# A change to a kernel

A Trainium2 kernel in Tile. Each change is traced through the code before it is run; then its result is given, and at the end why.

## The inputs

From the reference program:

~~~python
D_MODEL = 2048
BATCH = 1
SEQ = 256
DEPTH = 1
CHUNK = 64
Q_BLOCK = 128
D_CONV = D_MODEL // 2
CONV_GROUPS = 8
CONV_K = 3
QK_NOPE = 128
QK_ROPE = 64
V_HEAD = 128
MLA_HEADS = (D_MODEL // 2) // V_HEAD
D_ATTN_OUT = MLA_HEADS * V_HEAD
Q_LORA = D_MODEL // 4
KV_LORA = D_MODEL // 4
ROPE_THETA = 10000.0
D_MIX = D_CONV + D_ATTN_OUT
IN_SPLIT_SIZES = (D_CONV, D_CONV, D_CONV, Q_LORA, KV_LORA, QK_ROPE)
IN_COLS = sum(IN_SPLIT_SIZES)
PEER_HEADS = 8
PEER_N_KEYS = 128
PEER_N_EXPERTS = PEER_N_KEYS * PEER_N_KEYS
PEER_QDIM = 256
PEER_TOPK = 16
PEER_TOKEN_BLOCK = 128
N_MOD = 6
EPS = 1e-6
NEG_INF = -1e30
kernel_name = 'hybrid_conv_mla_peer_adaln_block'
_drawn_inputs = setup_inputs
def setup_inputs(seed: int = 0) -> dict:
    key = jax.random.key(seed)
    ks = jax.random.split(key, 20)
    f32 = jnp.float32
    nrm = lambda k, shape, s: jax.random.normal(k, shape, f32) * s
    gain = lambda k, shape: 1.0 + 0.02 * jax.random.normal(k, shape, f32)
    L = DEPTH
    return {
        'x': jax.random.normal(ks[0], (BATCH, SEQ, D_MODEL), f32),
        'c': jax.random.normal(ks[1], (BATCH, D_MODEL), f32),
        'w_ada': nrm(ks[2], (L, D_MODEL, N_MOD * D_MODEL), 0.5 * D_MODEL ** -0.5),
        'b_ada': nrm(ks[3], (L, N_MOD * D_MODEL), 0.02),
        'g_norm_mix': gain(ks[4], (L, D_MODEL)),
        'w_in': nrm(ks[5], (L, D_MODEL, IN_COLS), D_MODEL ** -0.5),
        'conv_w': nrm(ks[6], (L, CONV_K, D_CONV), CONV_K ** -0.5),
        'g_q_lat': gain(ks[7], (L, Q_LORA)),
        'w_uq': nrm(ks[8], (L, Q_LORA, MLA_HEADS * (QK_NOPE + QK_ROPE)), Q_LORA ** -0.5),
        'g_kv_lat': gain(ks[9], (L, KV_LORA)),
        'w_ukv': nrm(ks[10], (L, KV_LORA, MLA_HEADS * (QK_NOPE + V_HEAD)), KV_LORA ** -0.5),
        'g_out_conv': gain(ks[11], (L, D_CONV)),
        'g_out_attn': gain(ks[12], (L, D_ATTN_OUT)),
        'w_out': nrm(ks[13], (L, D_MIX, D_MODEL), D_MIX ** -0.5),
        'g_norm_ffn': gain(ks[14], (L, D_MODEL)),
        'peer_w_q': nrm(ks[15], (L, D_MODEL, PEER_HEADS * PEER_QDIM), D_MODEL ** -0.5),
        'peer_sub_keys': nrm(ks[16], (L, PEER_HEADS, 2, PEER_N_KEYS, PEER_QDIM // 2), (PEER_QDIM // 2) ** -0.5),
        'peer_u': nrm(ks[17], (L, PEER_N_EXPERTS, D_MODEL), D_MODEL ** -0.5),
        'peer_v': nrm(ks[18], (L, PEER_N_EXPERTS, D_MODEL), PEER_HEADS ** -0.5),
        'g_final': gain(ks[19], (D_MODEL,)),
    }
def setup_inputs(seed=0):
    import zlib
    import numpy as np
    out = dict(_drawn_inputs(seed))
    spreads = {}
    factors = {'g_norm_mix': 6.227,
     'g_q_lat': 8.0,
     'g_kv_lat': 8.0,
     'g_out_conv': 53.746,
     'g_out_attn': 21.419,
     'g_norm_ffn': 24.758,
     'g_final': 24.733}
    for name, (base, spread) in spreads.items():
        noise = np.random.default_rng([zlib.crc32(name.encode()), seed]).standard_normal(out[name].shape)
        drawn = base * np.exp(spread * noise) if base else spread * noise
        out[name] = __import__('jax').numpy.asarray(drawn.astype(out[name].dtype))
    for name, factor in factors.items():
        out[name] = (out[name] * factor).astype(out[name].dtype)
    return out
~~~

## The kernel

This version passes the check below. Parts that the changes do not touch are left out, as marked.

~~~python
from contextlib import ExitStack
import numpy as np
import concourse.bass as bass
import concourse.tile as tile
from concourse import mybir
from concourse._compat import with_exitstack
F32 = mybir.dt.float32
F32R = mybir.dt.float32r
BF = mybir.dt.bfloat16
U32 = mybir.dt.uint32
AF = mybir.ActivationFunctionType
ALU = mybir.AluOpType
AX = mybir.AxisListType
PSUM = bass.MemoryType.PSUM
DRAM = bass.MemoryType.DRAM
D = 2048
T = 256
NC_ = D // 128
EPS = 1e-6
NEG = -1e30
HEADS = 8
PHEADS = 8
TOPK = 16
NBLK = 128
UPART = 64
WRAW = 3
SIDE = 3.4
HP = 100
PACE = 0.86
ABLK = 8
TB = 16
VEC = {}
_off = 0
for _n, _w in (("c", 16), ("b_ada", 80), ("g_norm_mix", 16), ("g_norm_ffn", 16), ("conv_w", 24),
               ("g_q_lat", 4), ("g_kv_lat", 4), ("g_out_conv", 8), ("g_out_attn", 8)):
    VEC[_n] = _off
    _off += _w
NVEC = _off
@with_exitstack
def hybrid_block_kernel(
    ctx: ExitStack,
    tc: tile.TileContext,
    xT: bass.AP,
    vecs: bass.AP,
    w_ada: bass.AP,
    w_in: bass.AP,
    w_uq: bass.AP,
    w_ukv: bass.AP,
    w_out: bass.AP,
    w_q: bass.AP,
    keys: bass.AP,
    peer_u: bass.AP,
    peer_v: bass.AP,
    b_gtf: bass.AP,
    g_final: bass.AP,
    c_rope: bass.AP,
    c_mask: bass.AP,
    c_mats: bass.AP,
    out: bass.AP,
):
    nc = tc.nc
    V, S, PE = nc.vector, nc.scalar, nc.tensor
    cst = ctx.enter_context(tc.tile_pool(name="cst", bufs=1))
    wp = ctx.enter_context(tc.tile_pool(name="wp", bufs=2))
    psp = ctx.enter_context(tc.tile_pool(name="psp", bufs=8, space=PSUM))
    drp = ctx.enter_context(tc.tile_pool(name="drp", bufs=1, space=DRAM))
    gd = drp.tile([T // TB, 128, 128, TB], F32, name="gd")
    xd = drp.tile([2, 128, 2048], F32, name="xd")
    def ps_tile(name):
        return psp.tile([128, 512], F32, tag="ps", name=name)
    vec = cst.tile([128, NVEC], F32, name="vec")
    S.dma_start(vec, vecs)
    mats = cst.tile([128, 2, 128], F32, name="mats")
    S.dma_start(mats, c_mats)
    ident = mats[:, 0]
    perm = mats[:, 1]
    ones = cst.tile([128, 128], F32, name="ones")
    V.memset(ones, 1.0)
    iota = cst.tile([128, 128], F32, name="iota")
    nc.gpsimd.iota(iota, pattern=[[1, 128]], base=0, channel_multiplier=0,
                   allow_small_or_imprecise_dtypes=True)
    modc = cst.tile([128, 5, 16], F32, name="modc")
    cact = cst.tile([128, 16], F32, name="cact")
    def vcol(name, i):
        o = VEC[name] + i
        return vec[:, o:o + 1]
    def load_raw(src, name):
        raw = wp.tile([128, 2048], F32, tag="wraw", name=name, bufs=WRAW)
        nc.sync.dma_start(raw, src)
        return raw
    def load_split(src, name):
        raw = load_raw(src, "r" + name)
        hi = wp.tile([128, 2048], F32R, tag="whi", name="h" + name)
        S.activation(hi, raw, AF.Copy)
        lo = wp.tile([128, 2048], F32R, tag="wlo", name="l" + name)
        V.tensor_tensor(lo, raw, hi.bitcast(F32), ALU.subtract)
        return hi, lo
    def split_to(src, hi, lo):
        S.activation(hi, src, AF.Copy)
        V.tensor_tensor(lo, src, hi.bitcast(F32), ALU.subtract)
    def mm3(dst, w, rhs, ncx, woff=0, sets=None):
        whi, wlo = w
        rhi, rlo = rhs
        sets = sets or (tuple(range(ncx)),)
        for cs in sets:
            for c in cs:
                sl = slice((woff + c) * 128, (woff + c + 1) * 128)
                PE.matmul(dst, lhsT=whi[:, sl], rhs=rhi[:, c], start=(c == sets[0][0]), stop=False)
                PE.matmul(dst, lhsT=whi[:, sl], rhs=rlo[:, c], start=False, stop=False)
            for c in cs:
                sl = slice((woff + c) * 128, (woff + c + 1) * 128)
                PE.matmul(dst, lhsT=wlo[:, sl], rhs=rhi[:, c], start=False, stop=(c == sets[-1][-1]))
    def rstd_of(pool, tag, ss, n, shape, name, bufs):
        def mk(k):
            return pool.tile(shape, F32, tag=tag, name=f"{name}{k}", bufs=bufs)
        v = mk("v")
        V.tensor_scalar(v, ss, 1.0 / n, EPS, ALU.mult, ALU.add)
        r = mk("r")
        S.activation(r, v, AF.Sqrt)
        V.reciprocal(r, r)
        V.scalar_tensor_tensor(v, v, -0.5, r, ALU.mult, ALU.mult)
        V.tensor_tensor(v, v, r, ALU.mult)
        V.scalar_tensor_tensor(r, v, 1.5, r, ALU.add, ALU.mult)
        return r
    def ada_acc(acc, m, k):
        raw = load_raw(w_ada[m, k], f"ada{m}_{k}")
        if k == 0:
            V.tensor_scalar(acc, raw, cact[:, 0:1], None, ALU.mult)
        else:
            V.scalar_tensor_tensor(acc, raw, cact[:, k:k + 1], acc, ALU.mult, ALU.add)
    with tc.tile_pool(name="pre", bufs=1) as pre:
        def s2(name):
            return pre.tile([128, 512], F32, tag="s2", name=name, bufs=6)
        def t8(name, dt=F32, shape=(128, 8, 256)):
            return pre.tile(list(shape), dt, tag="t8", name=name, bufs=6)
        xt = pre.tile([128, 16, 256], F32, name="xt")
        for i in range(2):
            S.dma_start(xt[:, 8 * i:8 * i + 8], xT[:, 8 * i:8 * i + 8])
        rope_t = pre.tile([128, 2, 256], F32, name="rope_t")
        mask_t = pre.tile([128, 2, 512], F32, name="mask_t")
        ec = s2("ec")
        S.activation(ec[:, :16], vec[:, :16], AF.Exp, scale=-1.0)
        V.tensor_scalar(ec[:, :16], ec[:, :16], 1.0, None, ALU.add)
        V.reciprocal(ec[:, :16], ec[:, :16])
        V.tensor_tensor(cact, vec[:, :16], ec[:, :16], ALU.mult)
        pending = []
        def spawn(gen):
            pending.append(gen)
            step(gen)
        def step(gen):
            if next(gen, StopIteration) is StopIteration:
                pending.remove(gen)
        def tick():
            for gen in list(pending):
                step(gen)
        def drain():
            while pending:
                tick()
        def ada_finish(m, acc):
            p = ps_tile(f"adaps{m}")
            for j in range(16):
                PE.matmul(p[:, j:j + 1], lhsT=acc[:, j * 128:(j + 1) * 128], rhs=ones[:, 0:1],
                          start=True, stop=True)
            b = VEC["b_ada"] + 16 * m
            V.tensor_tensor(modc[:, m], p[:, :16], vec[:, b:b + 16], ALU.add)
            if m in (1, 4):
                g = VEC["g_norm_mix" if m == 1 else "g_norm_ffn"]
                V.scalar_tensor_tensor(modc[:, m], modc[:, m], 1.0, vec[:, g:g + 16], ALU.add, ALU.mult)
        def ada_stream(ms):
            for m in ms:
                acc = t8(f"acc{m}", shape=(128, 2048))
                for k in range(16):
                    ada_acc(acc, m, k)
                    if k == 15:
                        ada_finish(m, acc)
                    yield
        def small(name, n):
            return pre.tile([128, n], F32, tag="sm", name=name, bufs=6)
        def ss_cols(dst, sq, i):
            for tt in range(2):
                PE.matmul(dst[:, 2 * i + tt:2 * i + tt + 1], lhsT=sq[:, tt * 128:(tt + 1) * 128],
                          rhs=ones[:, 0:1], start=True, stop=True)
        def rstd_cols(ps, k, n, nm):
            v = small(nm + "v", 8)[:, :k]
            V.tensor_scalar(v, ps[:, :k], 1.0 / n, EPS, ALU.mult, ALU.add)
            r = small(nm + "r", 8)[:, :k]
            S.activation(r, v, AF.Sqrt)
            V.reciprocal(r, r)
            V.scalar_tensor_tensor(v, v, -0.5, r, ALU.mult, ALU.mult)
            V.tensor_tensor(v, v, r, ALU.mult)
            V.scalar_tensor_tensor(r, v, 1.5, r, ALU.add, ALU.mult)
            return r
        def rstd_bc(r, cols, nm):
            pb = ps_tile(nm)
            for i, c in enumerate(cols):
                PE.matmul(pb[:, i * 128:(i + 1) * 128], lhsT=r[:, c:c + 1].to_broadcast([128, 128]),
                          rhs=ident, start=True, stop=True)
            return pb
        def htile(name):
            return (cst.tile([128, 16, 256], F32R, tag="hhi", name=name + "hi"),
                    cst.tile([128, 16, 256], F32R, tag="hlo", name=name + "lo"))
        def shift_split(src, shift, hi, lo):
            S.activation(hi, src, AF.Identity, bias=shift)
            V.scalar_tensor_tensor(lo, src, shift, hi.bitcast(F32), ALU.add, ALU.subtract)
        for _ in ada_stream((1,)):
            pass
        sacc = s2("sacc")
        for c in range(16):
            sq = s2(f"xsq{c}")
            S.activation(sq[:, :256], xt[:, c], AF.Square)
            if c == 0:
                V.tensor_copy(sacc[:, :256], sq[:, :256])
            else:
                V.tensor_tensor(sacc[:, :256], sacc[:, :256], sq[:, :256], ALU.add)
        pss = ps_tile("xss")
        ss_cols(pss, sacc, 0)
        r0 = rstd_cols(pss, 2, D, "n0")
        rb0 = rstd_bc(r0, (0, 1), "n0b")
        xs = [t8(f"xs{i}") for i in range(2)]
        for c in range(16):
            V.scalar_tensor_tensor(xs[c // 8][:, c % 8], xt[:, c], modc[:, 1, c:c + 1], rb0[:, :256],
                                   ALU.mult, ALU.mult)
        nc.gpsimd.dma_start(rope_t, c_rope)
        nc.gpsimd.dma_start(mask_t, c_mask)
        for _ in ada_stream((0,)):
            pass
        h = htile("h")
        for c in range(16):
            shift_split(xs[c // 8][:, c % 8], modc[:, 0, c:c + 1], h[0][:, c], h[1][:, c])
        ada = ada_stream((2, 4, 3))
        pace = [0.0]
        def feed(x):
            tick()
            pace[0] += x
            while pace[0] >= 1.0:
                pace[0] -= 1.0
                next(ada, None)
        def proj(src, nt, rhs, nm, sets=None):
            w = load_split(src[nt], f"{nm}{nt}")
            p = ps_tile(f"p{nm}{nt}")
            mm3(p[:, :256], w, rhs, 16, sets=sets)
            feed(PACE)
            return p[:, :256]
        lat = t8("lat")
        lathi = t8("lathi", F32R)
        latlo = t8("latlo", F32R)
        krT = pre.tile([128, 256], F32, name="krT")
        kr2 = pre.tile([128, 2, 256], F32, name="kr2")
        V.memset(kr2, 0.0)
        qrT = pre.tile([128, 4, 256], F32, name="qrT")
        m32 = cst.tile([128, 16, 256], F32, tag="big16", name="m32")
        def lat_chain(which, gname):
            sl = slice(4 * which, 4 * which + 4)
            lsq = s2(f"lsq{which}")
            acc = s2(f"lacc{which}")
            for i in range(2):
                S.activation(lsq.rearrange("p (c t) -> p c t", c=2),
                             lat[:, 4 * which + 2 * i:4 * which + 2 * i + 2], AF.Square)
                if i == 0:
                    V.tensor_tensor(acc[:, :256], lsq[:, :256], lsq[:, 256:], ALU.add)
                else:
                    V.tensor_tensor(acc[:, 256:], lsq[:, :256], lsq[:, 256:], ALU.add)
            V.tensor_tensor(acc[:, :256], acc[:, :256], acc[:, 256:], ALU.add)
            pl = ps_tile(f"ssl{which}")
            ss_cols(pl, acc, 0)
            r = rstd_cols(pl, 2, 512, f"rl{which}")
            yield
            rb = rstd_bc(r, (0, 1), f"rlb{which}")[:, :256]
            for c in range(4):
                i = 4 * which + c
                V.scalar_tensor_tensor(lat[:, i], lat[:, i], vcol(gname, c), rb, ALU.mult, ALU.mult)
            split_to(lat[:, sl], lathi[:, sl], latlo[:, sl])
        def rope(dst, raw, nm, after=None):
            yield
            sw = ps_tile(nm + "sw")
            PE.matmul(sw[:, :256], lhsT=perm, rhs=raw, start=True, stop=True)
            t2 = s2(nm + "t2")
            V.tensor_tensor(t2[:, :256], sw[:, :256], rope_t[:, 1], ALU.mult)
            V.tensor_tensor(dst, raw, rope_t[:, 0], ALU.mult)
            V.tensor_tensor(dst, dst, t2[:, :256], ALU.add)
            if after is not None:
                after()
        def kr_place():
            for i in range(2):
                V.tensor_copy(kr2[64 * i:64 * i + 64, i], krT[64 * i:64 * i + 64])
        def group_norm(g0, ng, nm):
            sg = ps_tile(nm + "ss")
            for i in range(0, ng, 2):
                sq = s2(f"{nm}sq{i}")
                S.activation(sq.rearrange("p (c t) -> p c t", c=2), m32[:, g0 + i:g0 + i + 2], AF.Square)
                for j in range(2):
                    ss_cols(sg, sq[:, j * 256:(j + 1) * 256], i + j)
            r = rstd_cols(sg, 2 * ng, 128, nm)
            yield
            for i in range(0, ng, 2):
                pb = rstd_bc(r, range(2 * i, 2 * i + 4), f"{nm}b{i}")
                for j in range(2):
                    g = g0 + i + j
                    gcol = vcol("g_out_conv", g) if g < 8 else vcol("g_out_attn", g - 8)
                    V.scalar_tensor_tensor(m32[:, g], m32[:, g], gcol, pb[:, j * 256:(j + 1) * 256],
                                           ALU.mult, ALU.mult)
        def conv_group(g):
            nt = 9 + 3 * g
            pc = proj(w_in, nt + 1, h, "win")
            cs = s2(f"cs{g}")
            S.activation(cs[:, :256], pc, AF.Copy)
            ph = proj(w_in, nt + 2, h, "win")
            z = s2(f"z{g}")
            V.memset(z[:, 0:2], 0.0)
            V.tensor_tensor(z[:, 2:258], cs[:, :256], ph, ALU.mult)
            y = m32[:, g]
            V.tensor_scalar(y, z[:, 0:256], vcol("conv_w", g), None, ALU.mult)
            V.scalar_tensor_tensor(y, z[:, 1:257], vcol("conv_w", 8 + g), y, ALU.mult, ALU.add)
            V.scalar_tensor_tensor(y, z[:, 2:258], vcol("conv_w", 16 + g), y, ALU.mult, ALU.add)
            pb = proj(w_in, nt, h, "win")
            V.tensor_tensor(y, y, pb, ALU.mult)
        def uq_tile(j):
            w = load_split(w_uq[j], f"wuq{j}")
            for n2 in range(2):
                p = ps_tile(f"puq{j}_{n2}")
                pv = p.rearrange("p (n t) -> p n t", n=2)
                for i in range(2):
                    mm3(pv[:, i], w, (lathi[:, 0:4], latlo[:, 0:4]), 4, woff=(2 * n2 + i) * 4)
                i0 = 4 * j + 2 * n2
                if i0 < 8:
                    S.activation(qnT[:, i0:i0 + 2], pv, AF.Copy)
                else:
                    raw = s2(f"qraw{i0}")
                    S.activation(raw, p, AF.Copy)
                    for i in range(2):
                        spawn(rope(qrT[:, i0 - 8 + i], raw[:, i * 256:(i + 1) * 256], f"qr{i0 + i}"))
            feed(PACE)
        def uk_tile(j):
            w = load_split(w_ukv[j], f"wuk{j}")
            for n2 in range(2):
                p = ps_tile(f"puk{j}_{n2}")
                pv = p.rearrange("p (n t) -> p n t", n=2)
                for i in range(2):
                    mm3(pv[:, i], w, (lathi[:, 4:8], latlo[:, 4:8]), 4, woff=(2 * n2 + i) * 4)
                i0 = 4 * j + 2 * n2
                S.activation(knT[:, i0:i0 + 2], pv, AF.Copy)
            feed(PACE)
        def uv_tile(j):
            whi, wlo = load_split(w_ukv[2 + j], f"wuv{j}")
            for tt in range(2):
                p = ps_tile(f"puv{j}_{tt}")
                tsl = slice(tt * 128, (tt + 1) * 128)
                for c in range(4):
                    csl = slice(c * 512, (c + 1) * 512)
                    PE.matmul(p, lhsT=lathi[:, 4 + c, tsl], rhs=whi[:, csl], start=(c == 0), stop=False)
                    PE.matmul(p, lhsT=latlo[:, 4 + c, tsl], rhs=whi[:, csl], start=False, stop=False)
                for c in range(4):
                    csl = slice(c * 512, (c + 1) * 512)
                    PE.matmul(p, lhsT=lathi[:, 4 + c, tsl], rhs=wlo[:, csl], start=False, stop=(c == 3))
                S.activation(vt[:, tt, j * 512:(j + 1) * 512], p, AF.Copy)
            feed(PACE)
        ATT_SCALE = float(192 ** -0.5)
        def attend(qt, h0):
            nk = qt + 1
            kv = 128 * nk
            G = 4 // nk
            qs = slice(qt * 128, (qt + 1) * 128)
            nm = f"at{qt}_{h0}"
            p = ps_tile(nm + "s")
            for g in range(G):
                hh = h0 + g
                dst = p[:, g * kv:(g + 1) * kv]
                PE.matmul(dst, lhsT=qnT[:, hh, qs], rhs=knT[:, hh, :kv], start=True, stop=False)
                PE.matmul(dst, lhsT=qrT[:, hh // 2, qs], rhs=kr2[:, hh % 2, :kv],
                          start=False, stop=True)
            s = s2(nm + "sm")
            V.scalar_tensor_tensor(s, p, ATT_SCALE, mask_t[:, qt], ALU.mult, ALU.add)
            st = pre.tile([128, 3, 4], F32, tag="st", name=nm + "st", bufs=3)
            sv = s.rearrange("p (g k) -> p g k", g=G)
            V.tensor_reduce(st[:, 0, :G], sv, AX.X, ALU.max, negate=True)
            for g in range(G):
                S.activation(sv[:, g], sv[:, g], AF.Exp, bias=st[:, 0, g:g + 1],
                             accum_out=st[:, 1, g:g + 1])
            V.reciprocal(st[:, 2, :G], st[:, 1, :G])
            V.tensor_tensor(sv, sv, st[:, 2, :G].unsqueeze(2).to_broadcast([128, G, kv]), ALU.mult)
            yield
            yield
            pt = ps_tile(nm + "pt")
            for i in range(4):
                PE.transpose(pt[:, i * 128:(i + 1) * 128], s[:, i * 128:(i + 1) * 128], ident)
            ptT = s2(nm + "ptT")
            S.activation(ptT, pt, AF.Copy)
            yield
            po = ps_tile(nm + "po")
            for g in range(G):
                hh = h0 + g
                for kt in range(nk):
                    i = g * nk + kt
                    PE.matmul(po[:, g * 128:(g + 1) * 128], lhsT=vt[:, kt, hh * 128:(hh + 1) * 128],
                              rhs=ptT[:, i * 128:(i + 1) * 128], start=(kt == 0), stop=(kt == nk - 1))
            S.activation(m32[:, 8 + h0:8 + h0 + G, qs],
                         po[:, :G * 128].rearrange("p (g t) -> p g t", g=G), AF.Copy)
        for which, gname in ((0, "g_q_lat"), (1, "g_kv_lat")):
            for c in range(4):
                i = 4 * which + c
                p = proj(w_in, i, h, "win")
                S.activation(lat[:, i], p, AF.Copy)
            spawn(lat_chain(which, gname))
        p = proj(w_in, 8, h, "win")
        kraw = s2("kraw")
        S.activation(kraw[:, :256], p, AF.Copy)
        spawn(rope(krT, kraw[:, :256], "kr", kr_place))
        conv_group(0)
        qnT = t8("qnT")
        knT = t8("knT")
        vt = pre.tile([128, 2, 1024], F32, tag="t8", name="vt", bufs=6)
        for j in (2, 0, 1):
            uq_tile(j)
        for j in range(2):
            uk_tile(j)
        for j in range(2):
            uv_tile(j)
        units = {1: (0, 0), 2: (1, 0), 3: (1, 2), 4: (0, 4), 5: (1, 4), 6: (1, 6)}
        for g in range(1, 8):
            if g in units:
                spawn(attend(*units[g]))
            if g == 7:
                spawn(group_norm(4, 2, "cn1"))
            conv_group(g)
            if g == 3:
                spawn(group_norm(0, 4, "cn0"))
            if g == 4:
                spawn(group_norm(8, 4, "an0"))
            if g == 6:
                tick()
                spawn(group_norm(12, 4, "an1"))
        drain()
        mg = htile("mg")
        for c in (0, 2, 8, 10, 12, 14, 4):
            split_to(m32[:, c:c + 2], mg[0][:, c:c + 2], mg[1][:, c:c + 2])
        spawn(group_norm(6, 2, "cn2"))
        sets = ((0, 1, 2, 3, 8, 9, 10, 11, 12, 13, 14, 15, 4, 5), (6, 7))
        xs1 = [t8(f"xs1_{i}") for i in range(2)]
        x1 = cst.tile([128, 2, 2048], F32, tag="big16", name="x1")
        sacc1 = s2("sacc1")
        def wout_evict(dt, p):
            V.scalar_tensor_tensor(xt[:, dt], p, modc[:, 2, dt:dt + 1], xt[:, dt], ALU.mult, ALU.add)
            sq = s2(f"x1sq{dt}")
            S.activation(sq[:, :256], xt[:, dt], AF.Square)
            if dt == 0:
                V.tensor_copy(sacc1[:, :256], sq[:, :256])
            else:
                V.tensor_tensor(sacc1[:, :256], sacc1[:, :256], sq[:, :256], ALU.add)
        def wout_scale(dt):
            V.tensor_scalar(xs1[dt // 8][:, dt % 8], xt[:, dt], modc[:, 4, dt:dt + 1], None, ALU.mult)
        ws = [load_split(w_out[dt], f"wout{dt}") for dt in range(2)]
        pw = [ps_tile(f"pwout{dt}") for dt in range(2)]
        for k in range(2):
            for dt in range(2):
                whi, wlo = ws[dt]
                for c in sets[k]:
                    sl = slice(c * 128, (c + 1) * 128)
                    PE.matmul(pw[dt][:, :256], lhsT=whi[:, sl], rhs=mg[0][:, c],
                              start=(k == 0 and c == sets[0][0]), stop=False)
                    PE.matmul(pw[dt][:, :256], lhsT=whi[:, sl], rhs=mg[1][:, c], start=False, stop=False)
                for c in sets[k]:
                    sl = slice(c * 128, (c + 1) * 128)
                    PE.matmul(pw[dt][:, :256], lhsT=wlo[:, sl], rhs=mg[0][:, c], start=False,
                              stop=(k == 1 and c == sets[1][-1]))
            if k == 0:
                drain()
                split_to(m32[:, 6:8], mg[0][:, 6:8], mg[1][:, 6:8])
                feed(2 * PACE)
        for dt in range(2):
            wout_evict(dt, pw[dt][:, :256])
        for dt in range(2, 16):
            p = proj(w_out, dt, mg, "wout")
            wout_evict(dt, p)
            if dt >= 8:
                wout_scale(2 * (dt - 8))
                wout_scale(2 * (dt - 8) + 1)
        for _ in ada:
            pass
        h2 = htile("h2")
        pss1 = ps_tile("x1ss")
        ss_cols(pss1, sacc1, 0)
        rb1 = rstd_bc(rstd_cols(pss1, 2, D, "n1"), (0, 1), "n1b")
        for c in range(0, 16, 2):
            xv = xs1[c // 8][:, c % 8:c % 8 + 2]
            V.tensor_tensor(xv, xv, rb1[:, :256].unsqueeze(1).to_broadcast([128, 2, 256]), ALU.mult)
            for j in range(2):
                shift_split(xv[:, j], modc[:, 3, c + j:c + j + 1], h2[0][:, c + j], h2[1][:, c + j])
        for tt in range(2):
            for d4 in range(4):
                p = ps_tile(f"x1p{tt}_{d4}")
                for j in range(4):
                    PE.transpose(p[:, j * 128:(j + 1) * 128],
                                 xt[:, 4 * d4 + j, tt * 128:(tt + 1) * 128], ident)
                S.activation(x1[:, tt, d4 * 512:(d4 + 1) * 512], p, AF.Copy)
            S.dma_start(xd[tt], x1[:, tt])
    ap_ = ctx.enter_context(tc.tile_pool(name="ap", bufs=1))
    gp = ctx.enter_context(tc.tile_pool(name="gp", bufs=2))
    sp = ctx.enter_context(tc.tile_pool(name="sp", bufs=1))
    def a8(name, shape=(128, 8, 256)):
        return ap_.tile(list(shape), F32, tag="A", name=name, bufs=UPART // ABLK)
    def g8(name, shape):
        return gp.tile(list(shape), F32, tag="G", name=name)
# ... lines 503 to 511 left out
    def m1(name, dt=F32):
        return sp.tile([128, 256], dt, tag="m1", name=name, bufs=4)
    def e2(name):
        return sp.tile([128, 512], F32, tag="e2", name=name, bufs=4)
    def top16(dv, di, s_, tmp):
        V.max(dv[:, 0:8], s_)
        V.max_index(di[:, 0:8], dv[:, 0:8], s_)
        V.match_replace(tmp, dv[:, 0:8], s_, -3.0e38)
        V.max(dv[:, 8:16], tmp)
        V.max_index(di[:, 8:16], dv[:, 8:16], tmp)
    def key_scores(q4):
        for tt in range(2):
            ps = ps_tile(f"psc{q4}_{tt}")
            for j in range(4):
                hp = 4 * q4 + j
                PE.matmul(ps[:, j * 128:(j + 1) * 128],
                          lhsT=qT[hp // 8][:, hp % 8, tt * 128:(tt + 1) * 128], rhs=keyT[:, hp],
                          start=True, stop=True)
            S.activation(sc[tt][:, 4 * q4:4 * q4 + 4].rearrange("p a b -> p (a b)"), ps, AF.Copy)
    def key_topk(q4):
        for tt in range(2):
            for hp in range(4 * q4, 4 * q4 + 4):
                top16(svs[tt][:, hp], sis[tt][:, hp], sc[tt][:, hp], e2(f"tmp{tt}_{hp}")[:, :128])
    for nt in range(16):
# ... lines 536 to 545 left out
    def oh_make(tt, q):
        ohs = []
        for j in range(2):
            oh = e2(f"oh{tt}_{q}_{j}").rearrange("p (j a i) -> p j a i", j=2, a=2)
            for jj in range(2):
                t = tt * 128 + q * 4 + 2 * j + jj
                V.tensor_scalar(oh[:, jj, 0], iota, i2T[:, t:t + 1], None, ALU.is_equal)
                V.tensor_scalar(oh[:, jj, 1], iota, i1T[:, t:t + 1], gT[:, t:t + 1],
                                ALU.is_equal, ALU.mult)
            ohs.append(oh)
        return ohs
# ... lines 557 to 570 left out
    def side_steps():
# ... lines 572 to 576 left out
        for tt in range(2):
            V.tensor_copy(sifs[tt], sis[tt])
            tk = sp.tile([128, 2048], F32, tag="tk", name=f"tk{tt}")
# ... lines 580 to 631 left out
        yield 0.1
    def gtf_steps(acc):
        for k in range(16):
            ada_acc(acc, 5, k)
            yield
    def gtf_finish(acc):
        bt = g8("bt", (128, 2048))
        nc.gpsimd.dma_start(bt, b_gtf.partition_broadcast(128))
        for j in range(4):
            p = ps_tile(f"gtfp{j}")
            sl = slice(j * 512, (j + 1) * 512)
            PE.matmul(p, lhsT=ones, rhs=acc[:, sl], start=True, stop=True)
            V.tensor_tensor(acc[:, sl], p, bt[:, sl], ALU.add)
# ... lines 645 to 647 left out
    for part in range(nparts):
# ... lines 649 to 667 left out
        if part == 0:
            for _ in side:
                pass
            gtf = sp.tile([128, 2048], F32, tag="tk", name="gtf")
# ... lines 672 to 711 left out
        if not last:
            oacc = cst.tile([128, 2, 2048], F32, tag="big16", name="oacc")
        for tt in range(2):
# ... lines 715 to 725 left out
            if last:
                fs = sp.tile([128, 4], F32, tag="fs", name=f"fs{tt}", bufs=2)
# ... lines 728 to 731 left out
                fsum = sp.tile([128, 1], F32, tag="fsum", name=f"fsum{tt}", bufs=2)
# ... lines 733 to 738 left out
def _col(a):
    a = np.asarray(a).reshape(-1, 128)
    return np.ascontiguousarray(a.T)
def _lhs_tiles(w):
    k, n = w.shape
    return np.ascontiguousarray(w.reshape(k // 128, 128, n // 128, 128).transpose(2, 1, 0, 3)).reshape(
        n // 128, 128, k)
def _consts():
    f = np.float32
    inv = (f(1.0) / (f(10000.0) ** (np.arange(0, 64, 2, dtype=f) / f(64)))).astype(f)
    ang = (np.arange(T, dtype=f)[:, None] * inv[None, :]).astype(f)
    cos, sin = np.cos(ang).T, np.sin(ang).T
    rope = np.empty((128, 2, T), f)
    rope[:, 0] = np.tile(cos, (4, 1))
    rope[:, 1] = np.concatenate([-sin, sin, -sin, sin], 0)
    mask = np.zeros((128, 2, 512), f)
    q = np.arange(128)
    m0 = np.where((np.arange(128)[None] // 64) <= (q[:, None] // 64), f(0), f(NEG))
    m1 = np.where((np.arange(256)[None] // 64) <= ((q[:, None] + 128) // 64), f(0), f(NEG))
    mask[:, 0] = np.tile(m0, (1, 4))
    mask[:, 1] = np.tile(m1, (1, 2))
    mats = np.zeros((128, 2, 128), f)
    mats[:, 0] = np.eye(128, dtype=f)
    pm = np.zeros((128, 128), f)
    for p in range(128):
        pm[p ^ 32, p] = 1.0
    mats[:, 1] = pm
    return rope, mask, mats
def kernel(**inputs):
    import concourse.bacc as _bacc
    import concourse.tile as _tile
    from concourse import mybir as _mybir
    from concourse.bass_utils import run_bass_kernel_spmd as _run
    a = {k: np.asarray(v) for k, v in inputs.items()}
    D2 = D // 2
    xT = np.ascontiguousarray(a["x"].reshape(T, 16, 128).transpose(2, 1, 0))
    vecs = np.concatenate([_col(a["c"]), _col(a["b_ada"][0][:5 * D]), _col(a["g_norm_mix"]),
                           _col(a["g_norm_ffn"]), _col(a["conv_w"]), _col(a["g_q_lat"]),
                           _col(a["g_kv_lat"]), _col(a["g_out_conv"]), _col(a["g_out_attn"])], 1)
    w_ada = np.ascontiguousarray(a["w_ada"][0].reshape(16, 128, 6, D).transpose(2, 0, 1, 3))
    w_in = a["w_in"][0]
    o = 3 * D2
    conv = w_in[:, :o].reshape(D, 3, 8, 128).transpose(0, 2, 1, 3).reshape(D, o)
    kr = w_in[:, o + 1024:]
    w_in = _lhs_tiles(np.concatenate([w_in[:, o:o + 1024], kr, kr, conv], 1))
    uq = a["w_uq"][0].reshape(512, 8, 192)
    uq = np.concatenate([uq[:, :, :128].reshape(512, 1024), uq[:, :, 128:].reshape(512, 512)], 1)
    uq = _lhs_tiles(uq).reshape(3, 4, 128, 512).transpose(0, 2, 1, 3).reshape(3, 128, 2048)
    ukv = a["w_ukv"][0].reshape(512, 8, 2, 128)
    uk = _lhs_tiles(ukv[:, :, 0].reshape(512, 1024)).reshape(2, 4, 128, 512).transpose(0, 2, 1, 3)
    uv = ukv[:, :, 1].reshape(4, 128, 2, 512).transpose(2, 1, 0, 3)
    ukv = np.concatenate([uk.reshape(2, 128, 2048), uv.reshape(2, 128, 2048)], 0)
    w_out = _lhs_tiles(a["w_out"][0])
    w_q = _lhs_tiles(a["peer_w_q"][0])
    keys = a["peer_sub_keys"][0].reshape(16, 128, 128).transpose(2, 0, 1)
    pu = a["peer_u"][0].reshape(128, 128, 16, 128).transpose(0, 3, 2, 1).reshape(128, 128, 2048)
    pv = a["peer_v"][0].reshape(128, 128, 2048)
    rope, mask, mats = _consts()
    named = [("xT", xT), ("vecs", vecs), ("w_ada", w_ada), ("w_in", w_in), ("w_uq", uq), ("w_ukv", ukv),
             ("w_out", w_out), ("w_q", w_q), ("keys", keys), ("peer_u", pu), ("peer_v", pv),
             ("b_gtf", a["b_ada"][0][5 * D:]), ("g_final", a["g_final"]),
             ("c_rope", rope), ("c_mask", mask), ("c_mats", mats)]
    nc = _bacc.Bacc("TRN2", target_bir_lowering=False, num_devices=1)
    arrays, args = {}, []
    for name, arr in named:
        arr = np.ascontiguousarray(arr)
        arrays[f"in_{name}_dram"] = arr
        args.append(nc.dram_tensor(f"in_{name}_dram", arr.shape, _mybir.dt.from_np(arr.dtype),
                                   kind="ExternalInput").ap())
    args.append(nc.dram_tensor("out_0_dram", (T, D), _mybir.dt.from_np(np.dtype("float32")),
# ... lines 809 to 811 left out
    r = _run(nc, [arrays], core_ids=[0])
    return r.results[0]["out_0_dram"].reshape(1, T, D)
~~~

## The check

Each version is built for the chip and then run in the instruction-level simulator with its race detector on. The run must end, and the outputs must be finite and agree with the reference within bounds. A version can fail by a data race, a semaphore race, a deadlock, NaN or inf, wrong values, a read of memory that it has not written, or a refusal by the build. The simulator fills memory that was never written with NaN and refuses most reads of bytes that still belong to an earlier tile. Tile gives a tile its slot at its first write; tiles of one tag take their slots in the order in which the code first writes them, while other ready work may be reordered; a deadlock over slots is found when the kernel is built.

## Change 1, to the kernel above

~~~diff
--- before.py
+++ after.py
@@ -26,7 +26,7 @@
 WRAW = 3
 SIDE = 3.4
 HP = 100
-PACE = 0.86
+PACE = 1.1
 ABLK = 8
 TB = 16
 VEC = {}
@@ -43,7 +43,9 @@
     xT: bass.AP,
     vecs: bass.AP,
     w_ada: bass.AP,
+    w_ada01: bass.AP,
     w_in: bass.AP,
+    w_in0: bass.AP,
     w_uq: bass.AP,
     w_ukv: bass.AP,
     w_out: bass.AP,
@@ -79,6 +81,9 @@
     iota = cst.tile([128, 128], F32, name="iota")
     nc.gpsimd.iota(iota, pattern=[[1, 128]], base=0, channel_multiplier=0,
                    allow_small_or_imprecise_dtypes=True)
+    zsel = cst.tile([128, 31], F32, name="zsel")
+    V.memset(zsel, 0.0)
+    V.memset(zsel[:, 15:16], 1.0)
     modc = cst.tile([128, 5, 16], F32, name="modc")
     cact = cst.tile([128, 16], F32, name="cact")
     def vcol(name, i):
@@ -123,7 +128,7 @@
         V.scalar_tensor_tensor(r, v, 1.5, r, ALU.add, ALU.mult)
         return r
     def ada_acc(acc, m, k):
-        raw = load_raw(w_ada[m, k], f"ada{m}_{k}")
+        raw = load_raw(w_ada[m - 2, k], f"ada{m}_{k}")
         if k == 0:
             V.tensor_scalar(acc, raw, cact[:, 0:1], None, ALU.mult)
         else:
@@ -159,20 +164,28 @@
         def ada_finish(m, acc):
             p = ps_tile(f"adaps{m}")
             for j in range(16):
-                PE.matmul(p[:, j:j + 1], lhsT=acc[:, j * 128:(j + 1) * 128], rhs=ones[:, 0:1],
-                          start=True, stop=True)
-            b = VEC["b_ada"] + 16 * m
-            V.tensor_tensor(modc[:, m], p[:, :16], vec[:, b:b + 16], ALU.add)
+                PE.matmul(p[:16, :128], lhsT=zsel[:, 15 - j:31 - j], rhs=acc[:, j * 128:(j + 1) * 128],
+                          start=(j == 0), stop=(j == 15))
+            row = s2(f"adarow{m}")
+            V.tensor_copy(row[:16, :128], p[:16, :128])
+            yield
+            PE.transpose(p[:, 256:272], row[:16, :128], ident[:16, :16])
+            ada_cols(m, 0, p[:, 256:272])
+        def ada_cols(m, c0, src):
+            n = src.shape[-1]
+            b = VEC["b_ada"] + 16 * m + c0
+            dst = modc[:, m, c0:c0 + n]
+            V.tensor_tensor(dst, src, vec[:, b:b + n], ALU.add)
             if m in (1, 4):
-                g = VEC["g_norm_mix" if m == 1 else "g_norm_ffn"]
-                V.scalar_tensor_tensor(modc[:, m], modc[:, m], 1.0, vec[:, g:g + 16], ALU.add, ALU.mult)
+                g = VEC["g_norm_mix" if m == 1 else "g_norm_ffn"] + c0
+                V.scalar_tensor_tensor(dst, dst, 1.0, vec[:, g:g + n], ALU.add, ALU.mult)
         def ada_stream(ms):
             for m in ms:
                 acc = t8(f"acc{m}", shape=(128, 2048))
                 for k in range(16):
                     ada_acc(acc, m, k)
                     if k == 15:
-                        ada_finish(m, acc)
+                        spawn(ada_finish(m, acc))
                     yield
         def small(name, n):
             return pre.tile([128, n], F32, tag="sm", name=name, bufs=6)
@@ -202,8 +215,8 @@
         def shift_split(src, shift, hi, lo):
             S.activation(hi, src, AF.Identity, bias=shift)
             V.scalar_tensor_tensor(lo, src, shift, hi.bitcast(F32), ALU.add, ALU.subtract)
-        for _ in ada_stream((1,)):
-            pass
+        nc.gpsimd.dma_start(rope_t, c_rope)
+        nc.gpsimd.dma_start(mask_t, c_mask)
         sacc = s2("sacc")
         for c in range(16):
             sq = s2(f"xsq{c}")
@@ -214,19 +227,56 @@
                 V.tensor_tensor(sacc[:, :256], sacc[:, :256], sq[:, :256], ALU.add)
         pss = ps_tile("xss")
         ss_cols(pss, sacc, 0)
-        r0 = rstd_cols(pss, 2, D, "n0")
-        rb0 = rstd_bc(r0, (0, 1), "n0b")
-        xs = [t8(f"xs{i}") for i in range(2)]
-        for c in range(16):
-            V.scalar_tensor_tensor(xs[c // 8][:, c % 8], xt[:, c], modc[:, 1, c:c + 1], rb0[:, :256],
-                                   ALU.mult, ALU.mult)
-        nc.gpsimd.dma_start(rope_t, c_rope)
-        nc.gpsimd.dma_start(mask_t, c_mask)
-        for _ in ada_stream((0,)):
-            pass
+        rb0 = rstd_bc(rstd_cols(pss, 2, D, "n0"), (0, 1), "n0b")
+        r0 = pre.tile([128, 256], F32, name="r0")
+        V.tensor_copy(r0, rb0[:, :256])
         h = htile("h")
-        for c in range(16):
-            shift_split(xs[c // 8][:, c % 8], modc[:, 0, c:c + 1], h[0][:, c], h[1][:, c])
+        NG0 = w_in0.shape[0]
+        pin = [ps_tile(f"pin{i}") for i in range(2 * NG0)]
+        for q in range(4):
+            for m in (1, 0):
+                acc = s2(f"acc{m}_{q}")
+                for kg in range(4):
+                    raw = t8(f"ada{m}_{q}_{kg}", shape=(128, 4, 512))
+                    nc.sync.dma_start(raw.rearrange("p a b -> p (a b)"), w_ada01[q, 1 - m, kg])
+                    for j in range(4):
+                        k = 4 * kg + j
+                        if k == 0:
+                            V.tensor_scalar(acc, raw[:, j], cact[:, 0:1], None, ALU.mult)
+                        else:
+                            V.scalar_tensor_tensor(acc, raw[:, j], cact[:, k:k + 1], acc, ALU.mult, ALU.add)
+                p = ps_tile(f"adaps{m}_{q}")
+                for j in range(4):
+                    PE.matmul(p[:, j:j + 1], lhsT=acc[:, j * 128:(j + 1) * 128], rhs=ones[:, 0:1],
+                              start=True, stop=True)
+                ada_cols(m, 4 * q, p[:, :4])
+                if m == 1:
+                    xs = s2(f"xs{q}a"), s2(f"xs{q}b")
+                    xsv = [x_.rearrange("p (c t) -> p c t", c=2) for x_ in xs]
+                    for j in range(4):
+                        c = 4 * q + j
+                        V.scalar_tensor_tensor(xsv[j // 2][:, j % 2], xt[:, c], modc[:, 1, c:c + 1], r0,
+                                               ALU.mult, ALU.mult)
+            w0 = [load_split(w_in0[g, q], f"win0_{g}_{q}") for g in range(1)]
+            for j in range(4):
+                c = 4 * q + j
+                shift_split(xsv[j // 2][:, j % 2], modc[:, 0, c:c + 1], h[0][:, c], h[1][:, c])
+            for g in range(NG0):
+                whi, wlo = w0[g] if g < len(w0) else load_split(w_in0[g, q], f"win0_{g}_{q}")
+                for n in range(4):
+                    dst = pin[2 * g + n // 2][:, (n % 2) * 256:(n % 2) * 256 + 256]
+                    for j in range(4):
+                        c = 4 * q + j
+                        sl = slice((4 * n + j) * 128, (4 * n + j + 1) * 128)
+                        PE.matmul(dst, lhsT=whi[:, sl], rhs=h[0][:, c],
+                                  start=(c == 0 and n % 2 == 0), stop=False, skip_group_check=True)
+                        PE.matmul(dst, lhsT=whi[:, sl], rhs=h[1][:, c], start=False, stop=False,
+                                  skip_group_check=True)
+                    for j in range(4):
+                        c = 4 * q + j
+                        sl = slice((4 * n + j) * 128, (4 * n + j + 1) * 128)
+                        PE.matmul(dst, lhsT=wlo[:, sl], rhs=h[0][:, c], start=False, stop=(c == 15),
+                                  skip_group_check=True)
         ada = ada_stream((2, 4, 3))
         pace = [0.0]
         def feed(x):
@@ -299,12 +349,18 @@
                     gcol = vcol("g_out_conv", g) if g < 8 else vcol("g_out_attn", g - 8)
                     V.scalar_tensor_tensor(m32[:, g], m32[:, g], gcol, pb[:, j * 256:(j + 1) * 256],
                                            ALU.mult, ALU.mult)
-        def conv_group(g):
-            nt = 9 + 3 * g
-            pc = proj(w_in, nt + 1, h, "win")
+        agenda = {}
+        tiles_done = [0]
+        def wtile(nt):
+            for gen in agenda.pop(tiles_done[0], ()):
+                spawn(gen())
+            tiles_done[0] += 1
+            return proj(w_in, nt, h, "win")
+        def conv_group(g, ps=None):
+            nt = 3 * g - 3
             cs = s2(f"cs{g}")
-            S.activation(cs[:, :256], pc, AF.Copy)
-            ph = proj(w_in, nt + 2, h, "win")
+            S.activation(cs[:, :256], ps[1] if ps else wtile(nt + 1), AF.Copy)
+            ph = ps[2] if ps else wtile(nt + 2)
             z = s2(f"z{g}")
             V.memset(z[:, 0:2], 0.0)
             V.tensor_tensor(z[:, 2:258], cs[:, :256], ph, ALU.mult)
@@ -312,8 +368,7 @@
             V.tensor_scalar(y, z[:, 0:256], vcol("conv_w", g), None, ALU.mult)
             V.scalar_tensor_tensor(y, z[:, 1:257], vcol("conv_w", 8 + g), y, ALU.mult, ALU.add)
             V.scalar_tensor_tensor(y, z[:, 2:258], vcol("conv_w", 16 + g), y, ALU.mult, ALU.add)
-            pb = proj(w_in, nt, h, "win")
-            V.tensor_tensor(y, y, pb, ALU.mult)
+            V.tensor_tensor(y, y, ps[0] if ps else wtile(nt), ALU.mult)
         def uq_tile(j):
             w = load_split(w_uq[j], f"wuq{j}")
             for n2 in range(2):
@@ -395,17 +450,19 @@
                               rhs=ptT[:, i * 128:(i + 1) * 128], start=(kt == 0), stop=(kt == nk - 1))
             S.activation(m32[:, 8 + h0:8 + h0 + G, qs],
                          po[:, :G * 128].rearrange("p (g t) -> p g t", g=G), AF.Copy)
+        def pin_nt(i):
+            return pin[i // 2][:, (i % 2) * 256:(i % 2) * 256 + 256]
         for which, gname in ((0, "g_q_lat"), (1, "g_kv_lat")):
-            for c in range(4):
-                i = 4 * which + c
-                p = proj(w_in, i, h, "win")
-                S.activation(lat[:, i], p, AF.Copy)
+            for c in range(2):
+                i = 4 * which + 2 * c
+                S.activation(lat[:, i:i + 2], pin[i // 2].rearrange("p (c t) -> p c t", c=2), AF.Copy)
             spawn(lat_chain(which, gname))
-        p = proj(w_in, 8, h, "win")
         kraw = s2("kraw")
-        S.activation(kraw[:, :256], p, AF.Copy)
+        S.activation(kraw[:, :256], pin_nt(8), AF.Copy)
         spawn(rope(krT, kraw[:, :256], "kr", kr_place))
-        conv_group(0)
+        conv_group(0, [pin_nt(9 + i) for i in range(3)])
+        conv_group(1)
+        drain()
         qnT = t8("qnT")
         knT = t8("knT")
         vt = pre.tile([128, 2, 1024], F32, tag="t8", name="vt", bufs=6)
@@ -415,20 +472,21 @@
             uk_tile(j)
         for j in range(2):
             uv_tile(j)
-        units = {1: (0, 0), 2: (1, 0), 3: (1, 2), 4: (0, 4), 5: (1, 4), 6: (1, 6)}
-        for g in range(1, 8):
-            if g in units:
-                spawn(attend(*units[g]))
-            if g == 7:
-                spawn(group_norm(4, 2, "cn1"))
+        drain()
+        agenda.update({
+            3: [lambda: attend(0, 0)],
+            5: [lambda: attend(1, 0)],
+            7: [lambda: attend(1, 2)],
+            9: [lambda: attend(0, 4)],
+            10: [lambda: group_norm(0, 4, "cn0")],
+            11: [lambda: attend(1, 4)],
+            12: [lambda: group_norm(8, 4, "an0")],
+            13: [lambda: attend(1, 6)],
+            16: [lambda: group_norm(4, 2, "cn1")],
+            18: [lambda: group_norm(12, 4, "an1")],
+        })
+        for g in range(2, 8):
             conv_group(g)
-            if g == 3:
-                spawn(group_norm(0, 4, "cn0"))
-            if g == 4:
-                spawn(group_norm(8, 4, "an0"))
-            if g == 6:
-                tick()
-                spawn(group_norm(12, 4, "an1"))
         drain()
         mg = htile("mg")
         for c in (0, 2, 8, 10, 12, 14, 4):
@@ -476,6 +534,7 @@
                 wout_scale(2 * (dt - 8) + 1)
         for _ in ada:
             pass
+        drain()
         h2 = htile("h2")
         pss1 = ps_tile("x1ss")
         ss_cols(pss1, sacc1, 0)
@@ -775,12 +834,17 @@
     vecs = np.concatenate([_col(a["c"]), _col(a["b_ada"][0][:5 * D]), _col(a["g_norm_mix"]),
                            _col(a["g_norm_ffn"]), _col(a["conv_w"]), _col(a["g_q_lat"]),
                            _col(a["g_kv_lat"]), _col(a["g_out_conv"]), _col(a["g_out_attn"])], 1)
-    w_ada = np.ascontiguousarray(a["w_ada"][0].reshape(16, 128, 6, D).transpose(2, 0, 1, 3))
+    w_ada = a["w_ada"][0].reshape(16, 128, 6, D)
+    ada01 = w_ada[:, :, 1::-1].reshape(4, 4, 128, 2, 4, 512).transpose(4, 3, 0, 2, 1, 5)
+    ada01 = np.ascontiguousarray(ada01).reshape(4, 2, 4, 128, 2048)
+    w_ada = w_ada[:, :, 2:].transpose(2, 0, 1, 3)
     w_in = a["w_in"][0]
     o = 3 * D2
     conv = w_in[:, :o].reshape(D, 3, 8, 128).transpose(0, 2, 1, 3).reshape(D, o)
     kr = w_in[:, o + 1024:]
     w_in = _lhs_tiles(np.concatenate([w_in[:, o:o + 1024], kr, kr, conv], 1))
+    w_in0 = w_in[:12].reshape(3, 4, 128, 4, 512).transpose(0, 3, 2, 1, 4).reshape(3, 4, 128, 2048)
+    w_in = w_in[12:]
     uq = a["w_uq"][0].reshape(512, 8, 192)
     uq = np.concatenate([uq[:, :, :128].reshape(512, 1024), uq[:, :, 128:].reshape(512, 512)], 1)
     uq = _lhs_tiles(uq).reshape(3, 4, 128, 512).transpose(0, 2, 1, 3).reshape(3, 128, 2048)
@@ -794,7 +858,7 @@
     pu = a["peer_u"][0].reshape(128, 128, 16, 128).transpose(0, 3, 2, 1).reshape(128, 128, 2048)
     pv = a["peer_v"][0].reshape(128, 128, 2048)
     rope, mask, mats = _consts()
-    named = [("xT", xT), ("vecs", vecs), ("w_ada", w_ada), ("w_in", w_in), ("w_uq", uq), ("w_ukv", ukv),
+    named = [("xT", xT), ("vecs", vecs), ("w_ada", w_ada), ("w_ada01", ada01), ("w_in", w_in), ("w_in0", w_in0), ("w_uq", uq), ("w_ukv", ukv),
              ("w_out", w_out), ("w_q", w_q), ("keys", keys), ("peer_u", pu), ("peer_v", pv),
              ("b_gtf", a["b_ada"][0][5 * D:]), ("g_final", a["g_final"]),
              ("c_rope", rope), ("c_mask", mask), ("c_mats", mats)]
~~~

### Trace

1. The hunks in order.
 - `PACE` goes from 0.86 to 1.1.
 - There are two new arguments, `w_ada01` and `w_in0`. `zsel` [128,31] is new in `cst`.
 - `ada_acc` indexes `w_ada[m - 2, k]`.
 - `ada_finish` becomes a generator: one accumulated [16,128] product, a row in tag `s2`, then a transpose into columns 256:272 of the same bank. `ada_cols` is split out.
 - The opening is rewritten: `r0` in SBUF, six `pin` banks, and a loop over four column quarters using `t8` for raw loads and `s2` for `acc`/`xs`.
 - `conv_group` uses `wtile` and `agenda`, or slices of `pin`. The lat/kr evictions read `pin`.
 - There are extra `drain()` calls, and the host layouts change.

2. Host layouts. `w_ada[:, :, 1::-1]` has m order (1,0). After `reshape(4,4,128,2,4,512)` the axes are kg, j, p, m, q, column, and `transpose(4,3,0,2,1,5)` gives q, m, kg, p, j, column. `w_ada01[q, 1 - m, kg]` with m=1 takes index 0, which is m=1. Chunk k=4kg+j meets `cact[:, k]`, and `_col` puts c[128k+p] there. The remainder keeps m=2..5, so `m - 2` gives 0..3, and m=5 in `gtf_steps` reads index 3. `w_in0` has axes g, q, p, n, (j, column), so `(4 * n + j) * 128` is chunk 4q+j of output tile 4g+n. The argument order matches `named`. These indices agree.

3. Do the shared `pin` banks lose sums? `start=(c == 0 and n % 2 == 0)` fires once per bank, at q=0, n even, j=0. For n=1, the first product at c=0 has start False into columns 256:512. The Trainium skill's PSUM page states that a first-flag matmul clears the written-bits of the whole 2 KiB bank, and that a later one overwrites where the bit is clear. So n=1 overwrites stale data, then adds. The middle trip q=2 has c=8..11 and no start; q=3 ends with c=15 and stop. The interleaved `adaps` products carry start=True, but in other banks. Both halves of a bank use the same weights in TensorE queue order. The sums hold.

4. Do eight PSUM slots suffice? First writes run: `xss`, `n0b`, `adaps1_0`, `adaps0_0`, pin0..5. `xss` is dead after `rstd_cols` and `n0b` after the copy to `r0`, so pin4 and pin5 can have their slots. From q=1 six are held, and `adaps1_q`, `adaps0_q` take the other two, each freed by `ada_cols`. After the loop, pin0 and pin1 are read before `ssl0` is written. The last pins are read by kr and `conv_group(0)`, with no dependence on a later bank. An in-order schedule exists.

5. Tag `s2`, six slots. In one quarter: acc1, xsa, xsb, acc0. acc1 is dead after its four products, and xsa/xsb after `shift_split`. With the next acc1 the live count stays under six. Later, `adarow` lives one tick. Beside it stand at most an attend `s`, a `ptT`, `cs`, `z` and a transient square, or during w_out `sacc1` and a transient square: six at worst, and in practice fewer because `cs` dies at `z`. No slot waits on a tile that comes later.

6. Tag `t8`, six slots. The raws rotate and die in each accumulation. Then first writes are lat, lathi, latlo, acc2, qnT, knT, vt. That is seven, but `lat` dies at the second `split_to`, which the `drain()` before `qnT` covers. acc4 starts at the 17th `next(ada)`. Ten feeds at 1.1 make only 11 advances by the end of `uv_tile`, so acc4 arrives after the last read of lathi/latlo. That closes.

7. The new finish. `zsel[:, 15 - j:31 - j]` puts the one at column j: j=0 slices 15:31 (one at 0), j=7 slices 8:24 (one at 7), j=15 slices 0:16 (one at 15). Row j of p is the column sum of block j, and the other rows gain zero. Start is at j=0 only. `row[:16, :128]` is written in full before the transpose reads it; input [16,128] with `ident[:16, :16]` gives [128,16]. The VectorE add takes one PSUM operand. `zsel` is set by two memsets before use.

8. Is `modc` ready at each reader now that finish is deferred? Feeds before w_out: 21 conv tiles (groups 1 to 7) + 3 + 2 + 2 = 28, or 30.8 credits. The m=2 finish is spawned at advance 16, feed 15, and its second half runs on the next tick, long before `wout_evict`. `feed(2 * PACE)` brings the total to about 33, so advance 32 spawns the m=4 finish there. Its second half runs in the feed of `proj` dt=2, and `wout_scale` begins at dt=8. The m=3 chain ends by the loop or by `for _ in ada`, and the added `drain()` precedes the `modc[:, 3` read in `shift_split`. Inside the opening, `ada_cols(1, 4q)` precedes the `xs` products and `ada_cols(0, 4q)` precedes `shift_split`.

9. Does the agenda read unfinished m32? `wtile` counts 0..2 in group 1, then 3 per group. `cn0` at 10 needs groups 0..3, and group 3 ends with tile 8. `cn1` at 16 needs groups 4 and 5, ending at tile 14. An attend needs three ticks after its spawn: the one at 7 ends in feed 9, before `an0` at 12; the one at 13 ends in feed 15, before `an1` at 18. All six attends are listed. qrT, kr2 and vt are complete by the end of `uv_tile`. `conv_group(0, ...)` gets tiles 9, 10, 11, and for later groups `3 * g - 3` equals 9+3g-12. The m32 order is sound.

10. Space. The early phase is cst 52,416 + wp 57,344 + pre about 92,500 = about 202,260 bytes, against about 212,800. Later `pre` is gone and `ap` 65,536, `gp` 16,384 and `sp` come in: m1 4,096, e2 8,192, tk 8,192, fs and fsum about 40 (128 if padded). That sums to about 212,200 to 212,290, within 5 KiB of the limit. `zsel` adds 124 to 128 bytes of it, leaving roughly 550 on the printed tiles. Lines 503 to 511 and other left-out lines could hold more `sp` tiles; this remains a small residual risk and not a finding.

11. Moved reads. `rope_t` and `mask_t` are loaded earlier by the same gpsimd DMAs, still ahead of `rope` and `attend`. `r0` is written before the `xs` products. `xsv` is set at m=1 and used after m=0 of the same q. `w0[g] if g < len(w0)` loads each weight once, with two slots per `whi`/`wlo` tag cycling behind their matmuls.

12. Weighing. No certain or possible fault was found on the printed lines. The riskiest new access is the odd half of each `pin` bank accumulating without its own start; the line `start=(c == 0 and n % 2 == 0)`, run first in that bank, closes it. The residual doubt lies in the tight later space and the open groups. The forecast is a pass.

Verdict before the run: it passes the check (chance of passing: 86 in 100).

### Result

The version passed the check.

## Why change 1 passed

A near version read memory that it had not written, or went out of bounds:

~~~text
RuntimeError: Attempt to read data for sbuf tensor modc_79 (id: 11) accessed memory that's uninitialized
~~~

From that version to this one:

~~~diff
--- before.py
+++ after.py
@@ -27,5 +27,5 @@
 SIDE = 3.4
 HP = 100
-PACE = 0.86
+PACE = 1.1
 ABLK = 8
 TB = 16
@@ -535,4 +535,5 @@
         for _ in ada:
             pass
+        drain()
         h2 = htile("h2")
         pss1 = ps_tile("x1ss")
~~~

The place most easily broken is `modc` under the deferred finish. `ada_finish` now yields before `ada_cols`, so those columns are written only at a later `tick()` or `drain()`. The rule is from the code: a generator's write is issued only when it is resumed, and readers follow program order.

In the passing version, 28 feeds at 1.1 give 30.8 credits and `feed(2 * PACE)` brings about 33. Advance 32 spawns the m=4 finish there, and the tick for dt=2 completes it. `wout_scale` starts at dt=8. The m=3 finish spawns in the feed at dt=15 at the earliest. No tick follows, so only the added `drain()` writes `modc[:, 3]` before `shift_split`.

The near version fails at both places. At 0.86, 28 feeds give 24.08, then 25.8; by dt=8 the total is 31.82, so advance 32 has not come. `wout_scale(0)` reads `modc[:, 4, 0:1]` unwritten, and the resume comes only at dt=10. Without `drain()`, the m=3 finish would stay suspended too.

The message names `modc_79` but no instruction; the m=4 read is likely the first. Either edit alone: not run. In the kernel before the change, `ada_finish` wrote `modc` at once, and 40 feeds at 0.86 (34.4) put m=4 before w_out.

On a chip. No chip run of this version is shown, and a pass in the simulator leaves that open.

The trace in hindsight. Step 8 decided it: its counts (28 feeds, 30.8, about 33, resume at dt=2, the drain before `modc[:, 3`) all recount. Step 3 has a false phrase: "Both halves of a bank use the same weights". They read different slices of one weight tile: for n=0, slices 0 to 3; for n=1, slices 4 to 7. Its conclusion about the bits stands. Step 12 named the `pin` halves as riskiest, while the near run broke at `modc`. Step 10 left a doubt over lines 503 to 511; the build's acceptance settles the space. The result also settles the doubt about the open groups.

To carry over. When a helper becomes a generator whose write follows a yield, count the scheduler's advances to each reader, and check that something resumes the last generator after its final feed.
